# A change to a kernel

A Trainium2 kernel in Tile for eight cores. Each change is traced through the code before it is run; then its result is given, and at the end why.

## The inputs

From the reference program:

~~~python
D_MODEL = 1024
BATCH = 1
SEQ = 1024
DEPTH = 1
CHUNK = 64
N_META = 16
Q_BLOCK = 128
EPS = 1e-6
NEG_INF = -1e30
ROPE_BASE = 10000.0
FOX_HEADS = 8
FOX_HEAD_DIM = D_MODEL // (2 * FOX_HEADS)
FOX_WIDTH = FOX_HEADS * FOX_HEAD_DIM
MLA_HEADS = 8
MLA_NOPE_DIM = 64
MLA_ROPE_DIM = 32
MLA_V_DIM = D_MODEL // (2 * MLA_HEADS)
MLA_Q_RANK = D_MODEL // 4
MLA_KV_RANK = D_MODEL // 8
MLA_QK_DIM = MLA_NOPE_DIM + MLA_ROPE_DIM
MLA_WIDTH = MLA_HEADS * MLA_V_DIM
D_MIX = FOX_WIDTH + MLA_WIDTH
IN_SPLITS = (FOX_WIDTH, FOX_WIDTH, FOX_WIDTH, FOX_HEADS, FOX_WIDTH,
             MLA_Q_RANK, MLA_KV_RANK, MLA_ROPE_DIM, MLA_WIDTH)
D_IN = sum(IN_SPLITS)
kernel_name = "hybrid_fox_mla_parallel_heads"
_drawn_inputs = setup_float32
def setup_float32(seed: int = 0) -> dict:
    key = jax.random.key(0)
    ks = jax.random.split(key, 14)
    n = jax.random.normal
    f32 = jnp.float32
    return {
        "x": n(ks[0], (BATCH, SEQ, D_MODEL), f32),
        "meta": n(ks[1], (N_META, D_MODEL), f32),
        "norm_pre": 1.0 + 0.05 * n(ks[2], (DEPTH, D_MODEL), f32),
        "norm_post": 1.0 + 0.05 * n(ks[3], (DEPTH, D_MODEL), f32),
        "w_in": n(ks[4], (DEPTH, D_MODEL, D_IN), f32) * D_MODEL ** -0.5,
        "b_f": 2.0 + 0.5 * n(ks[5], (DEPTH, FOX_HEADS), f32),
        "q_norm": 1.0 + 0.05 * n(ks[6], (DEPTH, MLA_Q_RANK), f32),
        "w_uq": n(ks[7], (DEPTH, MLA_Q_RANK, MLA_HEADS * MLA_QK_DIM), f32) * MLA_Q_RANK ** -0.5,
        "kv_norm": 1.0 + 0.05 * n(ks[8], (DEPTH, MLA_KV_RANK), f32),
        "w_ukv": n(ks[9], (DEPTH, MLA_KV_RANK, MLA_HEADS * (MLA_NOPE_DIM + MLA_V_DIM)), f32) * MLA_KV_RANK ** -0.5,
        "w_out": n(ks[10], (DEPTH, D_MIX, D_MODEL), f32) * D_MIX ** -0.5,
    }
def setup_float32(seed=0):
    import zlib
    import numpy as np
    out = dict(_drawn_inputs(seed))
    spreads = {}
    factors = {'q_norm': 5.054, 'kv_norm': 3.14}
    for name, (base, spread) in spreads.items():
        noise = np.random.default_rng([zlib.crc32(name.encode()), seed]).standard_normal(out[name].shape)
        drawn = base * np.exp(spread * noise) if base else spread * noise
        out[name] = __import__('jax').numpy.asarray(drawn.astype(out[name].dtype))
    for name, factor in factors.items():
        out[name] = (out[name] * factor).astype(out[name].dtype)
    return out
def setup_inputs():
    return {k: jnp.asarray(v).astype(jnp.bfloat16) for k, v in setup_float32(0).items()}
~~~

## The kernel

This version passes the check below.

~~~python
import numpy as np
import ml_dtypes
from concourse import mybir
import concourse.bass as bass
from concourse.masks import make_identity
from concourse.libnrt import PhysicalAddress
from concourse import replica_groups as rgs
BF = mybir.dt.bfloat16
F32 = mybir.dt.float32
A = mybir.AluOpType
AF = mybir.ActivationFunctionType
X = mybir.AxisListType.X
PSUM = bass.MemoryType.PSUM
NEG = -1e30
EPS = 1e-6
def input_shard_spec():
    return {}
def _consts():
    p = np.arange(128)
    bf = ml_dtypes.bfloat16
    triS = np.where(p[None, :] > p[:, None], NEG, 0.0)
    triT = triS.T
    mlaS = np.where((p[None, :] >= 64) & (p[:, None] < 64), NEG, 0.0)
    mlaT = mlaS.T
    upper = (p[:, None] <= p[None, :])
    group = ((p[:, None] % 32) == (p[None, :] % 32))
    metacol = (p < 16)[:, None]
    cb = np.concatenate([triS, triT, mlaS, mlaT, upper, group, metacol], axis=1).astype(bf)
    pos = np.concatenate([np.arange(1024) + 16, np.minimum(p, 15)]).astype(np.float32)
    inv = np.float32(10000.0) ** (-np.arange(0, 32, 2, dtype=np.float32) / np.float32(32))
    ang = pos[:, None] * inv[None, :].astype(np.float32)
    rope = np.concatenate([np.cos(ang), np.sin(ang)], axis=1).astype(np.float32)
    return cb, rope
def kernel(tc, ins, outs):
    nc = tc.nc
    cb_np, rope_np = _consts()
    ALL = [list(range(8))]
    x = ins["x"][0]
    w_in = ins["w_in"][0].rearrange("(k p) c -> p k c", p=128)
    nc.scalar.preload_act_table_set("natural_log_exp_and_others")
    with tc.tile_pool(name="sb", bufs=1) as pool, \
            tc.tile_pool(name="rot", bufs=3) as rot, \
            tc.tile_pool(name="pp", bufs=1, space=PSUM) as pp, \
            tc.manual_schedule():
        def bank(tag, bufs, dt=F32, n=512):
            return pp.tile([128, n], dt, name=tag, tag=tag, bufs=bufs)
        def col(ap, n):
            return ap.rearrange("p (k o) -> p k o", o=1).broadcast_to([128, ap.shape[1], n])
        junkw = pool.tile([128, 512], BF, name="junkw")
        nc.vector.memset(junkw[:].bitcast(F32), 0.0)
        xT = pool.tile([128, 8, 1024], BF, name="xT")
        xTm = pool.tile([128, 8, 128], BF, name="xTm")
        g8 = pool.tile([8, 128], BF, name="g8")
        nc.sync.dma_start(out=g8[:], in_=ins["norm_pre"][0].rearrange("(k p) -> k p", p=128))
        def load_x(t0, t1):
            nc.sync.dma_start_transpose(out=xT[:, :, 128 * t0:128 * t1], in_=x[128 * t0:128 * t1, :])
        load_x(0, 1)
        ident_t = pool.tile([128, 128], BF, name="ident")
        make_identity(nc, ident_t[:])
        ident = ident_t[:]
        apid = nc.scalar.partition_id()
        dpid = nc.vector.partition_id()
        gpid = nc.gpsimd.partition_id()
        wqk_raw = pool.tile([128, 8, 128], BF, name="wqk_raw")
        wn_raw = pool.tile([128, 8, 193], BF, name="wn_raw")
        def load_w(eng, i, dst, off, n=64):
            eng.dma_start(out=dst, in_=w_in[:, :, bass.ds(i * n + off, n)])
        load_w(nc.scalar, apid, wqk_raw[:, :, 0:64], 0)
        load_w(nc.scalar, apid, wqk_raw[:, :, 64:128], 512)
        load_w(nc.scalar, apid, wn_raw[:, :, 0:64], 1024)
        load_x(1, 2)
        pid = nc.sync.partition_id()
        load_w(nc.gpsimd, gpid, wn_raw[:, :, 64:65], 1536, 1)
        load_x(2, 3)
        load_x(3, 4)
        nc.vector.memset(xTm[:].bitcast(F32), 0.0)
        nc.sync.dma_start_transpose(out=xTm[:, :, 0:16], in_=ins["meta"][:, :])
        load_x(4, 6)
        load_x(6, 8)
        wlat = pool.tile([128, 8, 416], BF, name="wlat")
        nc.sync.dma_start(out=wlat[:], in_=w_in[:, :, 2056:2472])
        cb_d = nc.inline_tensor(cb_np)
        cb = pool.tile([128, 769], BF, name="cb")
        nc.sync.dma_start(out=cb[:], in_=cb_d[:, :])
        triS, triT, mlaS, mlaT = (cb[:, 128 * n:128 * n + 128] for n in range(4))
        bfb = pool.tile([128, 1], BF, name="bfb")
        nc.sync.dma_start(out=bfb[:], in_=ins["b_f"][0:1, bass.ds(pid, 1)].partition_broadcast(128))
        norms = pool.tile([128, 3], BF, name="norms")
        nc.sync.dma_start(out=norms[:, 0:2], in_=ins["q_norm"][0].rearrange("(k p) -> p k", p=128))
        nc.sync.dma_start(out=norms[:, 2:3], in_=ins["kv_norm"][0].rearrange("(k p) -> p k", p=128))
        rope_d = nc.inline_tensor(rope_np)
        rope_own = pool.tile([128, 32], F32, name="rope_own")
        nc.sync.dma_start(out=rope_own[:], in_=rope_d[bass.ds(pid * 128, 128), :])
        rope_meta = pool.tile([128, 32], F32, name="rope_meta")
        nc.sync.dma_start(out=rope_meta[:], in_=rope_d[1024:1152, :])
        load_w(nc.sync, pid, wn_raw[:, :, 65:129], 1544)
        load_w(nc.sync, pid, wn_raw[:, :, 129:193], 2472)
        wuq = pool.tile([128, 2, 768], BF, name="wuq")
        nc.sync.dma_start(out=wuq[:], in_=ins["w_uq"][0].rearrange("(k p) c -> p k c", p=128))
        wukv = pool.tile([128, 1024], BF, name="wukv")
        nc.sync.dma_start(out=wukv[:], in_=ins["w_ukv"][0])
        wukv_own = pool.tile([128, 128], BF, name="wukv_own")
        nc.sync.dma_start(out=wukv_own[:], in_=ins["w_ukv"][0][:, bass.ds(pid * 128, 128)])
        wout = pool.tile([128, 8, 1024], BF, name="wout")
        gpost = pool.tile([128, 256], BF, name="gpost")
        xres = pool.tile([128, 4, 256], BF, name="xres")
        def late_loads():
            for n in range(2):
                nc.sync.dma_start(out=wout[64 * n:64 * n + 64, :, :],
                                  in_=ins["w_out"][0][512 * n:512 * n + 512, :].rearrange("(r p) c -> p r c", p=64))
            xv = x.rearrange("(q t) d -> t q d", q=4)
            for g in range(4):
                nc.sync.dma_start(out=gpost[32 * g:32 * g + 32, :],
                                  in_=ins["norm_post"][0, 256 * g:256 * g + 256].partition_broadcast(32))
                nc.sync.dma_start(out=xres[32 * g:32 * g + 32, :, :],
                                  in_=xv[bass.ds(pid * 32, 32), :, 256 * g:256 * g + 256])
        eps = pool.tile([128, 1], F32, name="eps")
        nc.vector.memset(eps[:], EPS)
        onec = pool.tile([128, 1], BF, name="onec")
        nc.vector.memset(onec[:], 1.0)
        one32 = pool.tile([128, 1], F32, name="one32")
        nc.vector.memset(one32[:], 1.0)
        ones9 = pool.tile([128, 9], F32, name="ones9")
        nc.vector.memset(ones9[:], 1.0)
        gps0 = pp.tile([128, 8], BF, name="gps0", tag="C", bufs=1)
        nc.tensor.transpose(gps0[:], g8[:], ident_t[0:8, 0:8])
        gpre = pool.tile([128, 8], BF, name="gpre")
        nc.vector.tensor_copy(gpre[:], gps0[:])
        metaG = pool.tile([128, 8, 128], BF, name="metaG")
        pay = pool.tile([128, 8, 322], BF, name="pay")
        qT = pool.tile([128, 1024], BF, name="qT")
        kT = pool.tile([128, 1152], BF, name="kT")
        nc.gpsimd.memset(qT[64:128, :].bitcast(F32), 0.0)
        nc.gpsimd.memset(kT[64:128, :].bitcast(F32), 0.0)
        nc.gpsimd.memset(qT[64:67, :], 1.0)
        nc.gpsimd.memset(kT[96:97, 0:1040], 1.0)
        V = pool.tile([128, 9, 65], BF, name="V")
        nc.gpsimd.memset(V[:, 0:8, 64:65], 1.0)
        ones32 = pool.tile([128, 128], F32, name="ones32")
        nc.gpsimd.memset(ones32[:], 1.0)
        ones32 = ones32[:]
        mcol = {}
        for h in ("fox", "mla"):
            mcol[h] = pool.tile([128, 8, 3], F32, name=f"mcol_{h}")
            nc.gpsimd.memset(mcol[h][:], -3e38)
        kn = pool.tile([128, 8, 97], BF, name="kn")
        nc.gpsimd.memset(kn[:, :, 96:97], 1.0)
        nc.gpsimd.tensor_tensor(metaG[:], xTm[:], col(gpre[:], 128), A.mult)
        nc.gpsimd.memset(pay[:].bitcast(F32), 0.0)
        nc.gpsimd.memset(pay[:, :, 320:321], 1.0)
        ygs_t = [pool.tile([128, 8, 256], BF, name=f"yg{p}") for p in range(4)]
        for yg in ygs_t:
            nc.gpsimd.memset(yg[:].bitcast(F32), 0.0)
        upper_t = pool.tile([128, 257], F32, name="upper_t")
        upper, group, mcolmask = upper_t[:, 0:128], upper_t[:, 128:256], upper_t[:, 256:257]
        knm = pool.tile([128, 97], BF, name="knm")
        Vm = pool.tile([128, 65], BF, name="Vm")
        kTm = pool.tile([128, 128], BF, name="kTm")
        nc.gpsimd.memset(kTm[:].bitcast(F32), 0.0)
        norm32 = pool.tile([128, 3], F32, name="norm32")
        bf32 = pool.tile([128, 1], F32, name="bf32")
        negm = pool.tile([128, 9], F32, name="negm")
        nc.gpsimd.memset(negm[:, 1:9], -1.0)
        def late_setup():
            nc.gpsimd.tensor_copy(upper_t[:], cb[:, 512:769])
            for dst in (V[:, 8, 64:65], knm[:, 96:97], Vm[:, 64:65]):
                nc.gpsimd.tensor_copy(dst, mcolmask)
            nc.gpsimd.tensor_copy(norm32[:], norms[:])
            nc.gpsimd.tensor_copy(bf32[:], bfb[:])
            nc.gpsimd.tensor_scalar(negm[:, 0:1], mcolmask, -1.0, None, A.mult)
        wn = pool.tile([128, 8, 193], BF, name="wn")
        wqk = pool.tile([128, 8, 128], BF, name="wqk")
        nc.vector.scalar_tensor_tensor(wqk[:, :, 0:64], wqk_raw[:, :, 0:64], 0.125, col(gpre[:], 64), A.mult, A.mult)
        nc.vector.tensor_tensor(wqk[:, :, 64:128], wqk_raw[:, :, 64:128], col(gpre[:], 64), A.mult)
        def fold_wn(c0, c1, eng=None):
            (eng or nc.vector).tensor_tensor(wn[:, :, c0:c1], wn_raw[:, :, c0:c1], col(gpre[:], c1 - c0), A.mult)
        def warm(n, w=512):
            ps = bank("B", 2)
            for _ in range(n):
                nc.tensor.matmul(ps[:, 0:w], lhsT=junkw[:, 0:128], rhs=junkw[:, 0:w], start=True, stop=True)
        r = pool.tile([128, 9], F32, name="r")
        rh = pool.tile([128, 9], BF, name="rh")
        rl = pool.tile([128, 9], BF, name="rl")
        z = pool.tile([128, 9], F32, name="z")
        rbs = pool.tile([128, 1152], F32, name="rbs")
        ssall = bank("O", 2)
        def blk(t):
            return xTm[:] if t == 8 else xT[:, :, 128 * t:128 * t + 128]
        def rstd(dst, src, n):
            nc.scalar.activation(dst, src, AF.Ln, bias=eps[:], scale=1.0 / n)
            nc.scalar.activation(dst, dst, AF.Exp, scale=-0.5)
        sqs, qkb, natb = {}, {}, {}
        def square(t, dve=False):
            sqs[t] = rot.tile([128, 8, 128], BF, name="sq", tag="sq", bufs=6)
            if dve:
                nc.vector.tensor_tensor(sqs[t][:], blk(t), blk(t), A.mult)
            else:
                nc.scalar.activation(sqs[t][:], blk(t), AF.Square)
        def qk_mm(t):
            if t % 2 == 0:
                qkb[t] = bank("A", 3)
            ps, src = qkb[t - t % 2], blk(t)
            for k in range(8):
                nc.tensor.matmul(ps[:, 128 * (t % 2):128 * (t % 2) + 128], lhsT=wqk[:, k, :], rhs=src[:, k, :],
                                 start=(k == 0), stop=(k == 7))
        def ss_mm(t):
            for k in range(8):
                nc.tensor.matmul(ssall[:, t:t + 1], lhsT=sqs[t][:, k, :], rhs=onec[:], start=(k == 0), stop=(k == 7))
        def r_of(t0, n):
            rr = r[:, t0:t0 + n]
            rstd(rr, ssall[:, t0:t0 + n], 1024)
            nc.vector.tensor_copy(rh[:, t0:t0 + n], rr)
            nc.vector.tensor_tensor(rl[:, t0:t0 + n], rr, rh[:, t0:t0 + n], A.subtract)
        nv = {}
        def natv(t):
            half, u = (1, t - 4) if t >= 4 else (0, t)
            if half not in nv:
                nv[half] = bank("B", 2)
            src = blk(t)
            for k in range(8):
                nc.tensor.matmul(nv[half][:, 65 * u:65 * u + 65], lhsT=src[:, k, :], rhs=wn[:, k, 0:65],
                                 start=(k == 0), stop=(k == 7))
        gb = {}
        def natg(t):
            if t % 4 == 0:
                gb[t // 4] = bank("O", 2)
            src, o = blk(t), 128 * (t % 4)
            for k in range(8):
                nc.tensor.matmul(gb[t // 4][:, o:o + 128], lhsT=src[:, k, :], rhs=wn[:, k, 65:193],
                                 start=(k == 0), stop=(k == 7))
        def evac_g(h):
            nc.vector.tensor_tensor(gates[h][:], gb[h][:].rearrange("p (b c) -> p b c", b=4),
                                    col(r[:, 4 * h:4 * h + 4], 128), A.mult)
        def rb_mm(t0, n):
            rb = bank("C", 1)
            for u in range(n):
                j = t0 + u
                o = rb[:, 128 * u:128 * u + 128]
                nc.tensor.matmul(o, lhsT=rh[:, j:j + 1].to_broadcast([128, 128]), rhs=ident, start=True, stop=False)
                nc.tensor.matmul(o, lhsT=rl[:, j:j + 1].to_broadcast([128, 128]), rhs=ident, start=False, stop=True)
            nc.scalar.copy(rbs[:, 128 * t0:128 * (t0 + n)], rb[:, 0:128 * n])
        def evac_z(half):
            t0, n = (4, 5) if half else (0, 4)
            src = nv[half][:, 0:65 * n].rearrange("p (b c) -> p b c", b=n)
            nc.vector.tensor_tensor(z[:, 1 + t0:5 + t0], src[:, 0:4, 64], r[:, t0:t0 + 4], A.mult)
            if half:
                nc.vector.tensor_tensor(z[:, 0:1], src[:, 4, 64:65], r[:, 8:9], A.mult)
        def evac_v(half):
            t0, n = (4, 5) if half else (0, 4)
            src = nv[half][:, 0:65 * n].rearrange("p (b c) -> p b c", b=n)
            nc.vector.tensor_tensor(V[:, t0:t0 + n, 0:64], src[:, :, 0:64], col(r[:, t0:t0 + n], 64), A.mult)
        def evac_qk(t0, n):
            c0, w = 128 * t0, 128 * n
            if t0 < 8:
                nc.vector.tensor_tensor(qT[0:64, c0:c0 + w], qkb[t0][0:64, 0:w], rbs[0:64, c0:c0 + w], A.mult)
            nc.vector.tensor_tensor(kT[0:64, c0:c0 + w], qkb[t0][64:128, 0:w], rbs[64:128, c0:c0 + w], A.mult)
        gates = [pool.tile([128, 4, 128], F32, name=f"gates{h}") for h in range(2)]
        gE = [pool.tile([128, 4, 128], F32, name=f"gE{h}") for h in range(2)]
        gs = [pool.tile([128, 4, 128], BF, name=f"gs{h}") for h in range(2)]
        def silu_a(h):
            nc.gpsimd.tensor_scalar(gE[h][:], gates[h][:], -1.0, 80.0, A.mult, A.min)
        def silu_b(h, step):
            if step == 0:
                nc.scalar.activation(gE[h][:], gE[h][:], AF.Exp)
            elif step == 1:
                nc.scalar.activation(gE[h][:], gE[h][:], AF.Ln, bias=one32[:])
            else:
                nc.scalar.activation(gE[h][:], gE[h][:], AF.Exp, scale=-1.0)
                nc.gpsimd.tensor_tensor(gs[h][:], gates[h][:], gE[h][:], A.mult)
        nz = pool.tile([128, 9], F32, name="nz")
        lf = pool.tile([128, 9], F32, name="lf")
        pre = pool.tile([128, 9], F32, name="pre")
        ncum = pool.tile([128, 9], F32, name="ncum")
        n3 = pool.tile([128, 9, 3], BF, name="n3")
        def logf_a():
            nc.vector.tensor_scalar(z[:], z[:], bf32[:, 0:1], None, A.add)
            nc.vector.scalar_tensor_tensor(nz[:], z[:], -1.0, z[:], A.mult, A.min)
            nc.scalar.activation(nz[:], nz[:], AF.Exp)
            nc.scalar.activation(nz[:], nz[:], AF.Ln, bias=one32[:])
        def logf_b():
            nc.vector.scalar_tensor_tensor(lf[:], z[:], 0.0, nz[:], A.min, A.subtract)
            nc.vector.tensor_tensor(lf[:, 0:1], lf[:, 0:1], mcolmask, A.mult)
            nc.vector.memset(pre[:, 0:1], 0.0)
            nc.vector.tensor_tensor_scan(pre[:, 1:9], ones9[:, 0:8], lf[:, 0:8], 0.0, A.mult, A.add)
        def cum_mm():
          cps = bank("O", 2)
          nc.tensor.matmul(cps[:, 0:9], lhsT=upper, rhs=lf[:], start=True, stop=False)
          nc.tensor.matmul(cps[:, 0:9], lhsT=ones32, rhs=pre[:], start=False, stop=True)
          return cps
        def cum_parts(cps):
          nc.vector.tensor_tensor(n3[:, :, 0], cps[:, 0:9], negm[:], A.mult)
          nc.vector.tensor_tensor(ncum[:], cps[:, 0:9], negm[:], A.mult)
          nc.vector.tensor_tensor(n3[:, :, 1], ncum[:], n3[:, :, 0], A.subtract)
          nc.vector.tensor_tensor(ncum[:], ncum[:], n3[:, :, 0], A.subtract)
          nc.vector.tensor_tensor(n3[:, :, 2], ncum[:], n3[:, :, 1], A.subtract)
        def cum_rows(c):
            tiles = range(4 * c, min(9, 4 * c + 4))
            cr = bank("B", 2) if c < 2 else bank("C", 1)
            for u, j in enumerate(tiles):
                src = 0 if j == 8 else j + 1
                nc.tensor.matmul(cr[0:3, 128 * u:128 * u + 128], lhsT=n3[:, src, :], rhs=ident, start=True, stop=True)
            nn = 128 * len(tiles)
            if c == 1:
                nc.vector.tensor_copy(kT[64:67, 512 * c:512 * c + nn], cr[0:3, 0:nn])
            else:
                nc.scalar.copy(kT[64:67, 512 * c:512 * c + nn], cr[0:3, 0:nn])
        ownG = pool.tile([128, 8, 128], BF, name="ownG")
        rown = pool.tile([128, 1], F32, name="rown")
        qn = pool.tile([128, 8, 96], BF, name="qn")
        rp = pool.tile([128, 8, 64], F32, name="rp")
        e = pool.tile([128, 8, 322], BF, name="e")
        ems_t = [pool.tile([128, 8, 32], BF, name=f"em{p}") for p in range(4)]
        chan = {}
        yos = []
        def send(dst, src, **kw):
            cc, sems = chan["cc"], chan["sems"]
            sem = sems.pop(0)
            inc = cc.remote_dma_broadcast_einops(dst, src, remote_sem=sem, **kw)
            cc.wait_inc(sem, inc, acquire=[dst])
        def rope(dst, src, tab, nh, scl, eng=None):
            eng = eng or nc.vector
            c = tab[:, 0:16].rearrange("p (o f) -> p o f", o=1).broadcast_to([128, nh, 16])
            s = tab[:, 16:32].rearrange("p (o f) -> p o f", o=1).broadcast_to([128, nh, 16])
            tmp = rot.tile([128, nh, 64], F32, name="rp", tag=f"rp{nh}", bufs=2)
            for o, (xs, t) in enumerate((((0, 16), c), ((16, 32), s), ((0, 16), s), ((16, 32), c))):
                if scl is None:
                    eng.tensor_tensor(tmp[:, :, 16 * o:16 * o + 16], src[:, :, xs[0]:xs[1]], t, A.mult)
                else:
                    eng.scalar_tensor_tensor(tmp[:, :, 16 * o:16 * o + 16], src[:, :, xs[0]:xs[1]], scl, t, A.mult, A.mult)
            eng.tensor_tensor(dst[:, :, 0:16], tmp[:, :, 0:16], tmp[:, :, 16:32], A.subtract)
            eng.tensor_tensor(dst[:, :, 16:32], tmp[:, :, 32:48], tmp[:, :, 48:64], A.add)
        latb = {}
        ro, rm = rown[:], r[:, 8:9]
        cl = pool.tile([128, 416], BF, name="cl")
        clm = pool.tile([128, 160], BF, name="clm")
        junk = pool.tile([128, 256], F32, name="junk")
        s2 = pool.tile([128, 3], F32, name="s2")
        rs2 = pool.tile([128, 3], F32, name="rs2")
        cT = pool.tile([128, 512], BF, name="cT")
        kr1 = pool.tile([128, 1, 32], BF, name="kr1")
        qr = pool.tile([128, 8, 32], F32, name="qr")
        def lat_mm():
            nc.vector.tensor_copy(rown[:], r[:, bass.ds(dpid, 1)])
            lat = bank("A", 3)
            for k in range(8):
                nc.tensor.matmul(lat[:, 0:416], lhsT=ownG[:, k, :], rhs=wlat[:, k, :], start=(k == 0), stop=(k == 7))
            return lat
        def lat_evac(lat):
            nc.vector.tensor_scalar(cl[:], lat[:, 0:416], ro, None, A.mult)
            nc.scalar.activation(junk[:], cl[:, 0:256], AF.Square, scale=256.0 ** -0.5, accum_out=s2[:, 0:1])
            nc.scalar.activation(junk[:, 0:128], cl[:, 256:384], AF.Square, scale=128.0 ** -0.5, accum_out=s2[:, 1:2])
            rstd(rs2[:, 0:2], s2[:, 0:2], 1)
            rope(kr1[:], cl[:, 384:416].rearrange("p (o f) -> p o f", o=1), rope_own[:], 1, None, nc.gpsimd)
            nc.gpsimd.tensor_copy(kn[:, :, 64:96], kr1[:].broadcast_to([128, 8, 32]))
        def lat_tp():
            tp = bank("O", 2, BF, 1024)
            for n in range(3):
                nc.tensor.transpose(tp[:, 128 * n:128 * n + 128], cl[:, 128 * n:128 * n + 128], ident)
            for n in range(3):
                nc.vector.tensor_scalar(cT[:, 128 * n:128 * n + 128], tp[:, 128 * n:128 * n + 128], norm32[:, n:n + 1], None, A.mult)
        def latm_mm():
            latm = bank("A", 3)
            for k in range(8):
                nc.tensor.matmul(latm[:, 0:160], lhsT=metaG[:, k, :], rhs=wlat[:, k, 256:416], start=(k == 0), stop=(k == 7))
            nc.vector.tensor_scalar(clm[:], latm[:, 0:160], rm, None, A.mult)
            nc.scalar.activation(junk[:, 0:128], clm[:, 0:128], AF.Square, accum_out=s2[:, 2:3])
            rstd(rs2[:, 2:3], s2[:, 2:3], 128)
            rope(knm[:, 64:96].rearrange("p (o f) -> p o f", o=1), clm[:, 128:160].rearrange("p (o f) -> p o f", o=1),
                 rope_meta[:], 1, None, nc.gpsimd)
        def latm_tp():
            tp = bank("A", 3, BF, 1024)
            nc.tensor.transpose(tp[:, 0:128], clm[:, 0:128], ident)
            nc.vector.tensor_scalar(cT[:, 384:512], tp[:, 0:128], norm32[:, 2:3], None, A.mult)
        def mla_q(n):
            qp = bank("A", 3)
            for k in range(2):
                nc.tensor.matmul(qp[:, 0:384], lhsT=cT[:, 128 * k:128 * k + 128], rhs=wuq[:, k, 384 * n:384 * n + 384],
                                 start=(k == 0), stop=(k == 1))
            v = qp[:, 0:384].rearrange("p (h c) -> p h c", h=4)
            nc.scalar.activation(qr[:, 4 * n:4 * n + 4, :], v[:, :, 64:96], AF.Copy, scale=rs2[:, 0:1])
            nc.scalar.activation(qn[:, 4 * n:4 * n + 4, 0:64], v[:, :, 0:64], AF.Copy, scale=rs2[:, 0:1])
            if n == 1:
                rope(qn[:, :, 64:96], qr[:], rope_own[:], 8, None)
        def mla_kv(n):
            kvp = bank("A", 3)
            nc.tensor.matmul(kvp[:], lhsT=cT[:, 256:384], rhs=wukv[:, 512 * n:512 * n + 512], start=True, stop=True)
            v = kvp[:].rearrange("p (h c) -> p h c", h=4)
            if n == 0:
                nc.scalar.activation(kn[:, 0:4, 0:64], v[:, :, 0:64], AF.Copy, scale=rs2[:, 1:2])
                nc.scalar.activation(pay[:, 0:4, 256:320], v[:, :, 64:128], AF.Copy, scale=rs2[:, 1:2])
            else:
                nc.vector.tensor_scalar(kn[:, 4:8, 0:64], v[:, :, 0:64], rs2[:, 1:2], None, A.mult)
                nc.vector.tensor_scalar(pay[:, 4:8, 256:320], v[:, :, 64:128], rs2[:, 1:2], None, A.mult)
        def mla_kvm():
            kvm = bank("A", 3)
            nc.tensor.matmul(kvm[:, 0:128], lhsT=cT[:, 384:512], rhs=wukv_own[:], start=True, stop=True)
            nc.scalar.activation(knm[:, 0:64], kvm[:, 0:64], AF.Copy, scale=rs2[:, 2:3])
            nc.scalar.activation(Vm[:, 0:64], kvm[:, 64:128], AF.Copy, scale=rs2[:, 2:3])
        def mla_tk():
            tk = bank("A", 3, BF, 1024)
            for hh in range(8):
                nc.tensor.transpose(tk[0:97, 128 * hh:128 * hh + 128], kn[:, hh, :], ident)
            nc.scalar.copy(pay[0:97, :, 128:256], tk[0:97, :].rearrange("p (h c) -> p h c", h=8))
        def mla_tm():
            tm = bank("A", 3, BF, 1024)
            nc.tensor.transpose(tm[0:97, 0:128], knm[:], ident)
            nc.scalar.copy(kTm[0:97, :], tm[0:97, 0:128])
        def mla_tq():
            tq = bank("A", 3, BF, 1024)
            for hh in range(8):
                nc.tensor.transpose(tq[0:96, 128 * hh:128 * hh + 128], qn[:, hh, :], ident)
            nc.vector.tensor_copy(pay[0:96, :, 0:128], tq[0:96, :].rearrange("p (h c) -> p h c", h=8))
        def mla_send():
            send(e[:], pay[:], rearrange="R P S F -> S P R F")
        def q_of(h, i, rows):
            return qT[0:rows, 128 * i:128 * i + 128] if h == "fox" else e[0:rows, i, 0:128]
        def k_of(h, j, rows):
            if h == "fox":
                return kT[0:rows, 128 * j:128 * j + 128]
            return kTm[0:rows, :] if j == 8 else e[0:rows, j, 128:256]
        def v_of(h, j):
            if h == "fox":
                return V[:, j, :]
            return Vm[:] if j == 8 else e[:, j, 256:321]
        def kspan(h, j0, j1, rows):
            if h == "fox":
                return kT[0:rows, 128 * j0:128 * j1].rearrange("p (j c) -> p j c", c=128)
            return e[0:rows, j0:j1, 128:256]
        def max_meta(h):
            ps = bank("B", 2)
            for i in range(8):
                nc.tensor.matmul(ps[:, 16 * i:16 * i + 16], lhsT=q_of(h, i, 128), rhs=k_of(h, 8, 128)[:, 0:16],
                                 start=True, stop=True)
            nc.vector.tensor_reduce(mcol[h][:, :, 2], ps[:, 0:128].rearrange("p (i c) -> p i c", i=8), axis=X, op=A.max)
        def max_chunk(h, i, c):
            j0, j1 = 4 * c, min(i + 1, 4 * c + 4)
            n = 128 * (j1 - j0)
            ps = bank("B", 2)
            last = j1 == i + 1
            nc.tensor.matmul(ps[:, 0:n], lhsT=q_of(h, i, 128), rhs=kspan(h, j0, j1, 128), start=True, stop=not last)
            if last:
                nc.tensor.matmul(ps[:, n - 128:n], lhsT=ident, rhs=triS if h == "fox" else mlaS, start=False, stop=True)
            nc.vector.tensor_reduce(mcol[h][:, i, c:c + 1], ps[:, 0:n], axis=X, op=A.max)
            if i % 2 and last:
                mb = rot.tile([128, 2], BF, name="mb", tag="mb")
                nc.vector.tensor_reduce(mb[:], mcol[h][:, i - 1:i + 1, :], axis=X, op=A.max, negate=True)
                mbs[h, i // 2] = mb
        def max_block(h, i):
            for c in range(i // 4 + 1):
                max_chunk(h, i, c)
        mbs = {}
        def max_rows(h, p):
            mb = mbs[h, p]
            ps = bank("C", 1)
            for u in range(2):
                nc.tensor.matmul(ps[:, 128 * u:128 * u + 128], lhsT=mb[:, u:u + 1].to_broadcast([128, 128]), rhs=ident,
                                 start=True, stop=True)
            if h == "fox":
                nc.scalar.copy(qT[96:97, 256 * p:256 * p + 256], ps[96:97, 0:256])
            else:
                nc.scalar.copy(e[96:97, 2 * p:2 * p + 2, 0:128], ps[96:97, 0:256].rearrange("p (j c) -> p j c", c=128))
        mix = pool.tile([128, 8, 128], BF, name="mix")
        mixu = pool.tile([128, 8, 64], F32, name="mixu")
        mixm = pool.tile([128, 6, 64], F32, name="mixm")
        Obank = {}
        def gate_fox(h):
            nc.gpsimd.tensor_tensor(mix[:, 4 * h:4 * h + 4, 0:64], mixu[:, 4 * h:4 * h + 4, :], gs[h][:, :, 0:64], A.mult)
        finished = set()
        pend = []
        def finish_pair(h, p):
            O = Obank.pop((h, p))[:, 0:130].rearrange("p (u c) -> p u c", u=2)
            finished.update([(h, 2 * p), (h, 2 * p + 1)])
            rc = rot.tile([128, 2], F32, name="rc", tag="rc")
            nc.vector.reciprocal(rc[:], O[:, :, 64])
            if h == "mla" and p == 3:
                for u in range(2):
                    i = 2 * p + u
                    nc.vector.scalar_tensor_tensor(mix[:, i, 64:128], O[:, u, 0:64], rc[:, u:u + 1], gs[i // 4][:, i % 4, 64:128],
                                                   A.mult, A.mult)
                return
            o0, mu = (0, mixu) if h == "fox" else (64, mixm)
            nc.vector.tensor_tensor(mu[:, 2 * p:2 * p + 2, :], O[:, :, 0:64], col(rc[:], 64), A.mult)
            if h == "mla":
                nc.gpsimd.tensor_tensor(mix[:, 2 * p:2 * p + 2, 64:128], mu[:, 2 * p:2 * p + 2, :],
                                        gs[p // 2][:, 2 * (p % 2):2 * (p % 2) + 2, 64:128], A.mult)
        def flush():
            P, grp = pend.pop(0)
            for u, (h, i, j) in enumerate(grp):
                if j == 8 and i % 2 == 0:
                    Obank[h, i // 2] = bank("O", 2)
                o = 65 * (i % 2)
                nc.tensor.matmul(Obank[h, i // 2][:, o:o + 65], lhsT=P[:, 128 * u:128 * u + 128], rhs=v_of(h, j),
                                 start=(j == 8), stop=(j == i))
                if j == i and i % 2:
                    finish_pair(h, i // 2)
        def soft_group(grp):
            ps = bank("A", 3)
            for u, (h, i, j) in enumerate(grp):
                o = ps[:, 128 * u:128 * u + 128]
                diag = j == i
                nc.tensor.matmul(o, lhsT=k_of(h, j, 128), rhs=q_of(h, i, 128), start=True, stop=not diag)
                if diag:
                    nc.tensor.matmul(o, lhsT=ident, rhs=triT if h == "fox" else mlaT, start=False, stop=True)
            P = rot.tile([128, 512], BF, name="P", tag="P", bufs=4)
            n = 128 * len(grp)
            nc.scalar.activation(P[:, 0:n], ps[:, 0:n], AF.Exp, scale=1.0 if grp[0][0] == "fox" else 96.0 ** -0.5)
            pend.append((P, grp))
            if len(pend) > 2:
                flush()
        def groups(h, i0, i1):
            tiles = [(h, i, j) for i in range(i0, i1) for j in [8] + list(range(i + 1))]
            return [tiles[n:n + 4] for n in range(0, len(tiles), 4)]
        yw = outs[0][0]
        def piece(p):
            tp2 = bank("B", 2, BF, 1024)
            for u in range(2):
                nc.tensor.transpose(tp2[:, 128 * u:128 * u + 128], mix[:, 2 * p + u, :], ident)
            mt = rot.tile([128, 8, 32], BF, name="mt", tag="mt", bufs=4)
            nc.vector.tensor_copy(mt[:].rearrange("p s f -> p (s f)"), tp2[:, 0:256])
            em = ems_t[p]
            send(em[:], mt[:], rearrange="R P S F -> S P R F")
            return em
        ypb = {}
        def to_root(p, yg, yo):
            cc, sem = chan["cc"], chan["sems"].pop(0)
            yos.append(yo)
            for arm in tc.SwitchCoreId([mybir.EngineType.Pool], n=256):
                rank = arm.logical % 8
                node = arm.node_id_4
                phys = [rgs.logical_to_physical_core_id(arm.logical - rank + k, node) for k in range(8)]
                root = PhysicalAddress.from_phys(phys[0], node_id=node)
                masks = [rgs.get_dma_mask_from_physical(one, phys[0]) for one in phys]
                incs = [bin(m).count("1") for m in masks]
                cc.remote_dma(yg[:, rank, :], yo[:], remote_sem=sem, local_sem=chan["sent"], pid=root.pnc,
                              routing_id=root.rid, dma_engine_mask=masks[rank])
                if rank == 0:
                    cc.wait_inc(sem, sum(incs), acquire=[yg[:]])
                if len(yos) == 4:
                    cc.wait_inc(chan["sent"], 4 * incs[rank], acquire_for_writing=[one[:] for one in yos],
                                block_collective=True)
        def outproj_a(p):
            em = ems[p]
            yp = bank("A", 3)
            for rr_ in range(8):
                for g in range(4):
                    nc.tensor.matmul(yp[32 * g:32 * g + 32, 0:256], lhsT=em[:, rr_, :], rhs=wout[:, rr_, 256 * g:256 * g + 256],
                                     start=(rr_ == 0), stop=(rr_ == 7), tile_position=(0, 32 * g))
            js = rot.tile([128, 256], F32, name="js", tag="js", bufs=2)
            s1 = rot.tile([128, 1], F32, name="s1", tag="s1", bufs=2)
            nc.scalar.activation(js[:], yp[:, 0:256], AF.Square, scale=1.0 / 32, accum_out=s1[:])
            ypb[p] = yp, s1
        def outproj_b(p):
            yp, s1 = ypb.pop(p)
            gps = bank("C", 1)
            nc.tensor.matmul(gps[:, 0:1], lhsT=group, rhs=s1[:], start=True, stop=True)
            t1 = rot.tile([128, 256], F32, name="t1", tag="t1", bufs=2)
            nc.vector.tensor_tensor(t1[:], yp[:, 0:256], gpost[:], A.mult)
            r1 = rot.tile([128, 1], F32, name="r1", tag="r1", bufs=2)
            rstd(r1[:], gps[:, 0:1], 1)
            yo = rot.tile([128, 256], BF, name="yo", tag="yo", bufs=4)
            nc.vector.scalar_tensor_tensor(yo[:], t1[:], r1[:, 0:1], xres[:, p, :], A.mult, A.add)
            yg = ygs_t[p]
            to_root(p, yg, yo)
            for g in range(4):
                dst = yw[256 * p:256 * p + 256, 256 * g:256 * g + 256].rearrange("(r t) f -> t r f", r=8)
                nc.sync.dma_start(out=dst, in_=yg[32 * g:32 * g + 32, :, :])
        warm(8)
        square(0)
        qk_mm(0)
        warm(1)
        square(1)
        qk_mm(1)
        fold_wn(0, 65)
        ss_mm(0)
        ss_mm(1)
        natv(0)
        natv(1)
        square(2)
        r_of(0, 2)
        qk_mm(2)
        natv(2)
        square(3)
        qk_mm(3)
        natv(3)
        rb_mm(0, 2)
        square(8, True)
        evac_qk(0, 2)
        ss_mm(2)
        ss_mm(3)
        ss_mm(8)
        r_of(2, 2)
        r_of(8, 1)
        qk_mm(8)
        natv(8)
        square(4)
        square(5, True)
        rb_mm(2, 2)
        evac_qk(2, 2)
        rb_mm(8, 1)
        evac_qk(8, 1)
        evac_z(0)
        evac_v(0)
        qk_mm(4)
        natv(4)
        qk_mm(5)
        natv(5)
        ss_mm(4)
        ss_mm(5)
        square(6)
        square(7, True)
        r_of(4, 2)
        rb_mm(4, 2)
        evac_qk(4, 2)
        qk_mm(6)
        natv(6)
        qk_mm(7)
        natv(7)
        nc.gpsimd.tensor_tensor(ownG[:], xT[:, :, bass.ds(gpid * 128, 128)], col(gpre[:], 128), A.mult)
        ss_mm(6)
        ss_mm(7)
        r_of(6, 2)
        late_setup()
        evac_z(1)
        logf_a()
        fold_wn(65, 193, nc.gpsimd)
        lat = lat_mm()
        rb_mm(6, 2)
        lat_evac(lat)
        logf_b()
        lat_tp()
        cps = cum_mm()
        cum_parts(cps)
        evac_qk(6, 2)
        natg(0)
        natg(1)
        mla_q(0)
        mla_q(1)
        cum_rows(2)
        cum_rows(0)
        natg(2)
        natg(3)
        mla_kv(0)
        mla_kv(1)
        evac_v(1)
        outs_all = [e[:]] + [t[:] for t in ems_t] + [t[:] for t in ygs_t]
        with tc.collective(replica_groups=ALL, shared_outs=outs_all, sems=10) as cc:
            chan["cc"], chan["sems"], chan["sent"] = cc, list(cc.sems[:9]), cc.sems[9]
            natg(4)
            natg(5)
            max_meta("fox")
            mla_tk()
            mla_tq()
            mla_send()
            late_loads()
            max_block("fox", 0)
            max_block("fox", 1)
            evac_g(0)
            silu_a(0)
            cum_rows(1)
            max_rows("fox", 0)
            max_block("fox", 2)
            natg(6)
            natg(7)
            max_block("fox", 3)
            evac_g(1)
            silu_a(1)
            max_rows("fox", 1)
            ems = {}
            outd, opened = [], {}
            clock = [0]
            when = {}
            def advance():
                clock[0] += 1
                for q in range(4):
                    if ("mla", 2 * q + 1) in finished and q not in fin:
                        fin[q] = clock[0]
                q = len(ems)
                if q in fin and clock[0] > fin[q]:
                    ems[q] = piece(q)
                    when[q] = clock[0]
                for q in range(4):
                    if q in ems and q not in opened and clock[0] - when[q] >= 4:
                        outproj_a(q)
                        opened[q] = clock[0]
                    elif q in opened and q not in outd and clock[0] - opened[q] >= 2:
                        outproj_b(q)
                        outd.append(q)
            fin = {}
            def chunks(h, p):
                return [(max_chunk, h, i, c) for i in (2 * p, 2 * p + 1) for c in range(i // 4 + 1)]
            f2, f3 = chunks("fox", 2), chunks("fox", 3)
            m0, m1, m2, m3 = (chunks("mla", p) for p in range(4))
            items = [f2[0], (latm_mm,), f2[1], f2[2], (silu_b, 0, 0), f2[3], (latm_tp,), f3[0], (max_rows, "fox", 2),
                     (silu_b, 0, 1), f3[1], (mla_kvm,), f3[2], (silu_b, 0, 2), f3[3], (mla_tm,), (max_meta, "mla"),
                     (max_rows, "fox", 3), *m0, (silu_b, 1, 0), m1[0], (max_rows, "mla", 0), m1[1], (silu_b, 1, 1), m2[0],
                     (max_rows, "mla", 1), m2[1], (silu_b, 1, 2), m2[2], m2[3], m3[0], (max_rows, "mla", 2), *m3[1:],
                     (max_rows, "mla", 3)]
            ready = {("fox", 0), ("fox", 1)}
            def emit():
                fn, *arg = items.pop(0)
                fn(*arg)
                if fn is max_rows:
                    ready.add(tuple(arg))
            gated = 0
            for grp in groups("fox", 0, 8) + groups("mla", 0, 8):
                while any((h, i // 2) not in ready for h, i, j in grp):
                    emit()
                soft_group(grp)
                for _ in range(2):
                    if items:
                        emit()
                if ("fox", 3) in finished and gated == 0 or ("fox", 7) in finished and gated == 1:
                    gate_fox(gated)
                    gated += 1
                advance()
            while pend:
                flush()
            while len(ems) < 4:
                ems[len(ems)] = piece(len(ems))
            for q in range(4):
                if q not in opened:
                    outproj_a(q)
                if q not in outd:
                    outproj_b(q)
~~~

## The check

Each version is built for the chip and then run in the instruction-level simulator with its race detector on. The run must end, and the outputs must be finite and agree with the reference within bounds. A version can fail by a data race, a semaphore race, a deadlock, NaN or inf, wrong values, a read of memory that it has not written, or a refusal by the build. The simulator fills memory that was never written with NaN and refuses most reads of bytes that still belong to an earlier tile. Tile gives a tile its slot at its first write; tiles of one tag take their slots in the order in which the code first writes them, while other ready work may be reordered; a deadlock over slots is found when the kernel is built. The race detector takes semaphore waits and drains, with what follows from them, as order. Queue order serves between TensorE's matmuls and transposes, except in the row-tile case below; on another engine it does not order a compute instruction's write after an earlier compute instruction's read, whatever the distance. It also counts as data races, when nothing orders them, two engines on one PSUM bank and 32-partition quadrant, reads included; two matmuls from different row tiles of one tiling mode into one bank and quadrant; and two Pool instructions in which different Q7 cores both read or both write the same 16 partitions, the cores being counted from each operand's start partition. A wait on an engine's compute instruction covers its earlier compute instructions. Most reads of SBUF or PSUM bytes last written under another tensor's name are refused, padding included.

## Change 1, to the kernel above

~~~diff
--- before.py
+++ after.py
@@ -300,10 +300,7 @@
                 src = 0 if j == 8 else j + 1
                 nc.tensor.matmul(cr[0:3, 128 * u:128 * u + 128], lhsT=n3[:, src, :], rhs=ident, start=True, stop=True)
             nn = 128 * len(tiles)
-            if c == 1:
-                nc.vector.tensor_copy(kT[64:67, 512 * c:512 * c + nn], cr[0:3, 0:nn])
-            else:
-                nc.scalar.copy(kT[64:67, 512 * c:512 * c + nn], cr[0:3, 0:nn])
+            nc.scalar.copy(kT[64:67, 512 * c:512 * c + nn], cr[0:3, 0:nn])
         ownG = pool.tile([128, 8, 128], BF, name="ownG")
         rown = pool.tile([128, 1], F32, name="rown")
         qn = pool.tile([128, 8, 96], BF, name="qn")
@@ -538,13 +535,17 @@
                 if len(yos) == 4:
                     cc.wait_inc(chan["sent"], 4 * incs[rank], acquire_for_writing=[one[:] for one in yos],
                                 block_collective=True)
-        def outproj_a(p):
+        def outproj_a(p, half):
             em = ems[p]
-            yp = bank("A", 3)
-            for rr_ in range(8):
+            if half == 0:
+                ypb[p] = bank("A", 3)
+            yp = ypb[p]
+            for rr_ in range(4 * half, 4 * half + 4):
                 for g in range(4):
                     nc.tensor.matmul(yp[32 * g:32 * g + 32, 0:256], lhsT=em[:, rr_, :], rhs=wout[:, rr_, 256 * g:256 * g + 256],
                                      start=(rr_ == 0), stop=(rr_ == 7), tile_position=(0, 32 * g))
+            if half == 0:
+                return
             js = rot.tile([128, 256], F32, name="js", tag="js", bufs=2)
             s1 = rot.tile([128, 1], F32, name="s1", tag="s1", bufs=2)
             nc.scalar.activation(js[:], yp[:, 0:256], AF.Square, scale=1.0 / 32, accum_out=s1[:])
@@ -654,17 +655,12 @@
             late_loads()
             max_block("fox", 0)
             max_block("fox", 1)
-            evac_g(0)
-            silu_a(0)
             cum_rows(1)
             max_rows("fox", 0)
             max_block("fox", 2)
-            natg(6)
-            natg(7)
             max_block("fox", 3)
-            evac_g(1)
-            silu_a(1)
-            max_rows("fox", 1)
+            evac_g(0)
+            silu_a(0)
             ems = {}
             outd, opened = [], {}
             clock = [0]
@@ -680,45 +676,65 @@
                     when[q] = clock[0]
                 for q in range(4):
                     if q in ems and q not in opened and clock[0] - when[q] >= 4:
-                        outproj_a(q)
+                        outproj_a(q, 0)
                         opened[q] = clock[0]
-                    elif q in opened and q not in outd and clock[0] - opened[q] >= 2:
-                        outproj_b(q)
-                        outd.append(q)
+                    elif q in opened and q not in outd:
+                        if clock[0] - opened[q] == 1:
+                            outproj_a(q, 1)
+                        elif clock[0] - opened[q] >= 3:
+                            outproj_b(q)
+                            outd.append(q)
             fin = {}
             def chunks(h, p):
                 return [(max_chunk, h, i, c) for i in (2 * p, 2 * p + 1) for c in range(i // 4 + 1)]
             f2, f3 = chunks("fox", 2), chunks("fox", 3)
             m0, m1, m2, m3 = (chunks("mla", p) for p in range(4))
-            items = [f2[0], (latm_mm,), f2[1], f2[2], (silu_b, 0, 0), f2[3], (latm_tp,), f3[0], (max_rows, "fox", 2),
-                     (silu_b, 0, 1), f3[1], (mla_kvm,), f3[2], (silu_b, 0, 2), f3[3], (mla_tm,), (max_meta, "mla"),
-                     (max_rows, "fox", 3), *m0, (silu_b, 1, 0), m1[0], (max_rows, "mla", 0), m1[1], (silu_b, 1, 1), m2[0],
-                     (max_rows, "mla", 1), m2[1], (silu_b, 1, 2), m2[2], m2[3], m3[0], (max_rows, "mla", 2), *m3[1:],
-                     (max_rows, "mla", 3)]
-            ready = {("fox", 0), ("fox", 1)}
-            def emit():
-                fn, *arg = items.pop(0)
-                fn(*arg)
-                if fn is max_rows:
-                    ready.add(tuple(arg))
+            def gate_in(h):
+                evac_g(h)
+                silu_a(h)
+            R = max_rows
+            slots = [[f2[0], (R, "fox", 1), (natg, 6)],
+                     [(natg, 7), f2[1], f2[2], (gate_in, 1)],
+                     [f2[3], f3[0], (R, "fox", 2), (latm_mm,)],
+                     [f3[1], (latm_tp,)],
+                     [f3[2], (mla_kvm,), f3[3]],
+                     [(mla_tm,), (R, "fox", 3)],
+                     [(max_meta, "mla"), m0[0], m0[1], (silu_b, 0, 0)],
+                     [m1[0], (R, "mla", 0), (silu_b, 0, 1)],
+                     [m1[1], m2[0], (silu_b, 0, 2)],
+                     [m2[1], (R, "mla", 1), (silu_b, 1, 0)],
+                     [m2[2], m2[3], (silu_b, 1, 1)],
+                     [m3[0], (R, "mla", 2), (silu_b, 1, 2)],
+                     [m3[1], m3[2]],
+                     [m3[3]],
+                     [(R, "mla", 3)]]
             gated = 0
-            for grp in groups("fox", 0, 8) + groups("mla", 0, 8):
-                while any((h, i // 2) not in ready for h, i, j in grp):
-                    emit()
+            for n, grp in enumerate(groups("fox", 0, 8) + groups("mla", 0, 8)):
                 soft_group(grp)
-                for _ in range(2):
-                    if items:
-                        emit()
-                if ("fox", 3) in finished and gated == 0 or ("fox", 7) in finished and gated == 1:
+                for fn, *arg in slots[n] if n < len(slots) else ():
+                    fn(*arg)
+                if n >= 9 and ("fox", 3) in finished and gated == 0 or n >= 12 and ("fox", 7) in finished and gated == 1:
                     gate_fox(gated)
                     gated += 1
                 advance()
             while pend:
                 flush()
-            while len(ems) < 4:
+                advance()
+            halves = [(q, half) for q in range(4) for half in range(2)
+                      if q not in opened or half == 1 and q not in outd and clock[0] - opened[q] < 1]
+            while len(ems) < 3:
                 ems[len(ems)] = piece(len(ems))
-            for q in range(4):
-                if q not in opened:
-                    outproj_a(q)
+            if halves[0][0] < 3:
+                outproj_a(*halves.pop(0))
+            if 3 not in ems:
+                ems[3] = piece(3)
+            while halves[0][0] < 3:
+                outproj_a(*halves.pop(0))
+            warm(3)
+            for q in range(3):
                 if q not in outd:
                     outproj_b(q)
+            warm(2)
+            for one in halves:
+                outproj_a(*one)
+            outproj_b(3)
~~~

### Trace

**1. The hunks, in order.**
- `cum_rows`: the c = 1 copy of `cr[0:3]` (tag B) into `kT[64:67, 512:1024]` moves from VectorE to ScalarE.
- `outproj_a(p, half)`: the 8-step accumulation in `yp` (tag A) is cut into steps 0-3 and 4-7; `ypb[p]` holds the bank, then `(yp, s1)`.
- Before the loop: `evac_g(0)`/`silu_a(0)` go after `max_block("fox", 3)`. `natg(6)`, `natg(7)`, `evac_g(1)`, `silu_a(1)` and `max_rows("fox", 1)` leave.
- `advance`: half 0 at `opened`, half 1 one tick later, `outproj_b` from three ticks on.
- `items`, `ready` and `emit` become the fixed list `slots`; gates get `n >= 9` and `n >= 12`.
- Tail: `advance()` after each flush, a `halves` list, `warm(3)` and `warm(2)` in tag B.

**2. The ScalarE copy.** ScalarE may read fp32 PSUM and write bf16 SBUF, and c = 0 and c = 2 use this same operand form, partitions 0-2 to 64-66. The readers of columns 512-1023 are chunks with c = 1, first `f2[1]`, and soft groups with i ≥ 4. Both stand after `cum_rows(1)`, and Tile tracks the read after write on `kT`. Closed.

**3. Does a soft group run before its row 96 is written?** The `ready` loop that enforced this is gone. Query block i has i + 2 tiles: 2, 3, 4, 5, 6, 7, 8, 9, in total 44, or 11 groups per head type. Starts are 0, 2, 5, 9, 14, 20, 27, 35.
- Fox pair 0: `max_rows("fox", 0)` precedes the loop.
- Pair 1 starts at tile 5, group 1; `(R, "fox", 1)` is in `slots[0]`, which runs after group 0 and before group 1.
- Pair 2 starts at tile 14, group 3; its R is in `slots[2]`.
- Pair 3 starts at tile 27, group 6; its R is in `slots[5]`.
- MLA pairs start at groups 11, 12, 14 and 17; their R entries are in slots 7, 9, 11 and 14.

Every row is written first.

**4. Does each R find its `mbs` entry?** `mb` is made by the last chunk of the odd block. Fox 1: `max_block("fox", 3)` before the loop. Fox 2: `f2[3]` opens `slots[2]`, before its R. Fox 3: `f3[3]` in slot 4, R in slot 5. MLA: `m0[1]` slot 6 then R slot 7; `m1[1]` slot 8 then R slot 9; `m2[3]` slot 10 then R slot 11; `m3[3]` slot 13 then R slot 14. `max_meta("mla")` opens slot 6, before `m0[0]`, so `mcol` column 2 is in place. At most a couple of `mb` tiles are live against 3 buffers.

**5. The meta chain.** `latm_mm` slot 2, `latm_tp` slot 3, `mla_kvm` slot 4, `mla_tm` slot 5, then `max_meta` slot 6 reads `kTm`. `Vm` is first read when group 11 is flushed at n = 13. The order clm, cT, knm, kTm holds.

**6. Tag O: does delaying `evac_g` starve `Obank`?** `gb[0]` and `gb[1]` fill both slots. The first flush is in `soft_group` at n = 2, when `pend` reaches 3. By then `evac_g(0)` has been issued before the loop, and slot 1 holds `(natg, 7)` and later `(gate_in, 1)`. Group 0 takes `Obank["fox", 0]` in the slot of `gb[0]`; group 1, flushed at n = 3, takes `Obank["fox", 1]` in that of `gb[1]`. Both last readers precede the new owners in program order. `natg(6)` is in slot 0, so `gb[1]` is whole when read.

**7. Gates.** `silu_b(0, 0..2)` are in slots 6, 7, 8, and `silu_b(1, 0..2)` in 9, 10, 11; both follow their `silu_a`. `gate_fox(0)` runs at n = 9 after `gs[0]`, and fox 3 was finished at n = 5. `gate_fox(1)` needs fox 7: group 10, flushed at n = 12. `gs[1]` is then written. MLA pair 0 finishes at n = 14, so its `gs` reads follow too, and `piece(0)` later still.

**8. The clock, by hand.** Group n ends at clock n + 1. MLA pairs finish in groups 12, 14, 17, 21, flushed at clocks 15, 17, 20 and 24. Pieces 0, 1, 2 go at 16, 18, 21. `opened[0]` = 20, its half 1 at 21, `outproj_b(0)` at 23 in the flush loop. `opened[1]` = 22, half 1 at 23. Pair 2 would open at 25, and the clock ends at 24.

**9. The tail.** `halves` = (2,0), (2,1), (3,0), (3,1): pair 0 is in `outd`, and pair 1 has difference 2. `len(ems)` is 3. Then a(2,0), `piece(3)`, a(2,1), `warm(3)`, b(1), b(2), `warm(2)`, a(3,0), a(3,1), b(3). `halves[0]` always exists, because the (3, ·) entries remain. Each half runs once, and `ypb[p]` is a pair before every `pop`.

**10. Slots of tags A and s1.** At clocks 21-22 one `yp` is live beside a soft bank. After clock 23 `yp` 1 lives alone, then 1 and 2, then 3: never more than 3. `s1` has two buffers: 1 and 2 are live together, and b(1) and b(2) precede the `s1` of 3. Tag B gets `warm` after the copy out of `tp2`. No cycle of slots.

**11. Does splitting the accumulation lose sums?** The Trainium skill's PSUM page says a `first_mm` matmul clears bits over its bank and written quadrants. Between the halves other matmuls go to other banks, and the four `g` outputs lie in separate quadrants. Start falls only at `rr_ == 0`, so half 1 adds. All use row tile 0.

**12. Semaphores.** Nine are popped: `mla_send`, pieces 0-2, root 0, piece 3, roots 1-3. Every core runs the same order. Rank 0 waits for root 0, which the peers send without needing piece 3. The wait on `sent` stays with the fourth `to_root`.

**13. Weighing.** No fault was found. The riskiest new access is the soft group's read of row 96 without the `ready` test, closed by `[f2[3], f3[0], (R, "fox", 2), (latm_mm,)]` and its fellows standing before groups 1, 3, 6, 11, 12, 14 and 17. Next is the O tag, closed by `(gate_in, 1)` in slot 1. The forecast is that the check passes.

Verdict before the run: it passes the check (chance of passing: 90 in 100).

### Result

The version passed the check.

## Why change 1 passed

A near version deadlocked:

~~~text
concourse.bass_interp.DeadlockException: Deadlock detected!
Tile O_839 (needed by I-840, InstMatmult from kernel.py::489) is waiting for a slot of tag 'O' (without tag= or offset=, a tile's tag is its name) of pool 'pp' (bufs=2); all of that tag's slots are held by O_625, O_696.
If the tiles on a line above must be live at the same time, raise bufs= for their tag or give some of them another tag.
Core 0, ins I-841, InstMatmult from kernel.py::489 deadlocked waiting for instruction I-840, InstMatmult from kernel.py::489 to start in instruction I-841
[cut]
~~~

From that version to this one:

~~~diff
--- before.py
+++ after.py
@@ -660,4 +660,6 @@
             max_block("fox", 2)
             max_block("fox", 3)
+            evac_g(0)
+            silu_a(0)
             ems = {}
             outd, opened = [], {}
@@ -693,9 +695,9 @@
             R = max_rows
             slots = [[f2[0], (R, "fox", 1), (natg, 6)],
-                     [f2[1], f2[2], (natg, 7)],
+                     [(natg, 7), f2[1], f2[2], (gate_in, 1)],
                      [f2[3], f3[0], (R, "fox", 2), (latm_mm,)],
-                     [f3[1], (latm_tp,), (gate_in, 0)],
+                     [f3[1], (latm_tp,)],
                      [f3[2], (mla_kvm,), f3[3]],
-                     [(mla_tm,), (R, "fox", 3), (gate_in, 1)],
+                     [(mla_tm,), (R, "fox", 3)],
                      [(max_meta, "mla"), m0[0], m0[1], (silu_b, 0, 0)],
                      [m1[0], (R, "mla", 0), (silu_b, 0, 1)],
~~~

Tag `O` has two buffers. Before the loop `natg(0)` and `natg(4)` have taken both, as `gb[0]` and `gb[1]`. The first flush comes at n = 2, when `pend` reaches 3: it flushes group 0, and `Obank[h, i // 2] = bank("O", 2)` asks for a slot for fox pair 0. A slot is free only after the last reader of a gate bank. In this version `evac_g(0)` stands before the loop, so `gb[0]` is read out first. Pair 1 asks at n = 3; `(gate_in, 1)` in slot 1 reads `gb[1]` before that, and `(natg, 7)` at the head of that slot completes the bank.

The near version had `(gate_in, 0)` in slot 3 and `(gate_in, 1)` in slot 5, both behind the flush at n = 2. The message says O_839, needed by a matmul, waits while O_625 and O_696 hold both slots. The hunk header of change 1 puts `def outproj_a(p, half):` at line 538, so line 489 is the matmul in `flush` and O_839 is an `Obank`. By the code's order it is the first one, and the two holders are `gb[0]` and `gb[1]`. `evac_g(0)` came later in VectorE's order, behind reductions such as that of `f2[3]` in slot 2, whose matmuls are queued on TensorE after the waiting one. The slot rule is the message's and the checker's; the order is in the code. The kernel before the change had both `evac_g` calls ahead of the loop. Tile finds this deadlock while building, so there was no program for a chip.

The trace in hindsight. Step 6 decided it: it asked about tag `O`, placed the first flush at n = 2 and named the two lines that free the slots. The near version's message confirms that question.

Step 10 is false at "At clocks 21-22 one `yp` is live beside a soft bank": `opened[1]` is 22 and `outproj_b(0)` comes at 23, so after clock 22 two `yp` banks are live, pairs 0 and 1. With the last soft bank that makes three, which the tag allows.

The other counts hold on a recount: starts 0, 2, 5, 9, 14, 20, 27, 35, eleven groups per head type, nine semaphores popped. The pass settles the slots of tags A, B and O, and the fixed `slots` list in place of the `ready` test.

To carry over. When evacuations are moved into or along a software-pipelined loop, compare the step at which the last reader of each bank of a tag is issued with the step at which the next tile of that tag is first written, counting the delay that the pending list adds.
